# A change to a kernel

A Trainium2 kernel in raw Bass. Each change is traced through the code before it is run; then its result is given, and at the end why.

## The inputs

From the reference program:

~~~python
D_MODEL = 1024
BATCH = 1
SEQ = 512
DEPTH = 2
CHUNK = 64
N_A_LAYERS = DEPTH // 2
N_B_LAYERS = DEPTH - N_A_LAYERS
MIX_WIDTH = D_MODEL
MEM_TOKENS = 256
MEM_HEADS = 4
MEM_WIDTH = D_MODEL // 4
MEM_HEAD_DIM = MEM_WIDTH // MEM_HEADS
A_WIDTH = MIX_WIDTH - MEM_WIDTH
A_HEADS = 4
A_HEAD_DIM = A_WIDTH // A_HEADS
A_CONV = 4
B_HEAD_DIM = 64
B_HEADS = A_WIDTH // B_HEAD_DIM
B_WIDTH = B_HEADS * B_HEAD_DIM
BAND_CHUNKS = 9
BAND = BAND_CHUNKS * CHUNK
KV_PAD = BAND - CHUNK
MAX_REL = 128
REL_SIZE = MAX_REL + CHUNK
D_FF = ((8 * D_MODEL // 3 + 127) // 128) * 128
FFN_CONV = 3
A_IN = 4 * A_WIDTH + 2 * A_HEADS + MEM_WIDTH
B_IN = B_WIDTH + MEM_WIDTH
EPS = 1e-6
DEPTH_2 = 1
QBLOCK = 128
MIX_WIDTH_2 = D_MODEL
DIFF_HEADS = 4
DIFF_DH = 64
DIFF_VD = 2 * DIFF_DH
FOX_HEADS = 8
FOX_DH = 64
ROPE_THETA = 500000.0
ROPE_DIM = DIFF_DH // 4
D_FF_2 = ((8 * D_MODEL // 3 + 255) // 256) * 256
EPS_2 = 1e-5
NEG = -1e30
DIFF_QK_W = DIFF_HEADS * 2 * DIFF_DH
def setup_inputs(seed=0):
    out = dict(first_inputs(seed))
    for name, value in second_inputs(seed + 1).items():
        if name != "x":
            out[name + "_2"] = value
    return out
def setup_inputs(seed=0):
    import zlib
    import numpy as np
    out = dict(_drawn_inputs(seed))
    spreads = {}
    factors = {'a_conv_b': 5.89,
     'ffn_conv_b': 3.694,
     'norm1_g_2': 3.664,
     'lam_q1_2': 198.712,
     'lam_k1_2': 3.925,
     'lam_q2_2': 24.067,
     'subln_g_2': 14.808,
     'norm2_g_2': 4.481,
     'normf_g_2': 23.194,
     'lam_k2_2': 5.022}
    for name, (base, spread) in spreads.items():
        noise = np.random.default_rng([zlib.crc32(name.encode()), seed]).standard_normal(out[name].shape)
        drawn = base * np.exp(spread * noise) if base else spread * noise
        out[name] = __import__('jax').numpy.asarray(drawn.astype(out[name].dtype))
    for name, factor in factors.items():
        out[name] = (out[name] * factor).astype(out[name].dtype)
    return out
~~~

## The kernel

This version passes the check below. Parts that the changes do not touch are left out, as marked.

~~~python
from contextlib import ExitStack
from functools import partial
import numpy as np
import concourse.bass as bass
from concourse import mybir
F32 = mybir.dt.float32
F32R = mybir.dt.float32r
BF16 = mybir.dt.bfloat16
ALU = mybir.AluOpType
ACT = mybir.ActivationFunctionType
AX = mybir.AxisListType
NEG = -1e30
# ... lines 13 to 32 left out
OUT_OF = {0: "A", 1: "B", 2: "C"}
# ... lines 34 to 64 left out
def wino_plan(up, upo, gate, gateo, down, idx, i):
# ... lines 66 to 73 left out
    for role in dict.fromkeys(roles):
        if role[0] == "D":
            _, g, c = role
            k0, nk = group_tiles(g)
            ncl = CHUNK // nk
            piece = (down, idx, k0, 1, nk, ncl * c, ncl)
# ... lines 80 to 83 left out
        out.append(("part", (piece,), 0, 4, 0, 256, (i,) + role))
    k0, nk = group_tiles(5)
    out += [(down, idx, k0, nk, 512 * mg, 512, (i, "T", mg)) for mg in (0, 1)]
    return out
def ffn_plan(up, upo, gate, gateo, down, idx, i):
# ... lines 89 to 91 left out
    for j0, j1, ks in ((0, 6, ((0, 4), (4, 4), (8, 4))), (6, 11, ((12, 4), (16, 3), (19, 3)))):
        for j in range(j0, j1):
            out.append((gate, idx, 0, 8, gateo + 256 * j, 256))
            out.append((up, idx, 0, 8, upo + 256 * j, 256))
        for mg in range(2):
            for k0, nk in ks:
                out.append((down, idx, k0, nk, 512 * mg, 512))
    return out
def plan():
    u = [("mem_w_kv", 0, 0, 8, 0, 256), ("a_w_in", 0, 0, 8, 3080, 256), ("mem_w_kv", 0, 0, 8, 256, 256)]
    u += [("a_w_in", 0, 0, 8, 256 * j, 256) for j in (0, 3, 6, 1, 4, 7, 2, 5, 8, 9, 10, 11)]
    u += [("a_w_out", 0, 0, 8, 256 * j, 256) for j in range(4)]
    u += ffn_plan("ffn_w_up", 0, "ffn_w_up", DFF, "ffn_w_down", 0, 0)
    u += [("b_w_in", 0, 0, 8, 256 * j, 256) for j in range(4)]
    u += [("mem_w_kv", 1, 0, 8, 0, 256), ("mem_w_kv", 1, 0, 8, 256, 256)]
    u += [("w_kv", None, k0, 4, 768, 512) for k0 in (0, 4)]
    u += [("w_kv", None, 0, 8, 256 * j, 256) for j in (0, 1, 2, 5)]
    u += [("b_w_out", 0, 0, 8, 256 * j, 256) for j in range(4)]
    u += ffn_plan("ffn_w_up", 0, "ffn_w_up", DFF, "ffn_w_down", 1, 1)
# ... lines 111 to 117 stand in the diff
def last_part(n):
    return 1 if n > 1 else 3
UNITS = plan()
WOFF = [0]
for _u in UNITS:
    WOFF.append(WOFF[-1] + _u[3] * _u[5])
ROLE = {_u[6]: n for n, _u in enumerate(UNITS) if len(_u) > 6}
def chunk_list():
    chunks, items, seen = [], [], set()
    for n, u in enumerate(UNITS):
        role = u[6] if len(u) > 6 else None
        if role is None or role[1] == "T":
            items.append(("unit", n))
# ... lines 131 to 135 left out
        for key in dict.fromkeys(SEQUENCE[i]):
            c = {"key": (i,) + key, "i": i, "sum": None, "unit": None}
            if key[0] == "q":
                _, s, q = key
                parts = [ROLE[i, b, s] for b in BLOCKS[q]]
                if q in SUMS:
                    c["sum"] = {6: [(i, "q", s, 5)], 3: [(i, "q", s, 6)]}.get(q, []) + parts
                    c["place"] = {5: 0, 6: 1, 3: 0, 7: 1}[q]
                else:
                    c["unit"] = parts[0]
            else:
                c["unit"] = ROLE[(i, "D") + key[1:]]
            items.append(("chunk", len(chunks)))
            chunks.append(c)
    return chunks, items
CHUNKS, ITEMS = chunk_list()
CHUNK_AT = {c["key"]: n for n, c in enumerate(CHUNKS)}
def weight_places():
    at, before, held, pos = {}, {}, {}, 0
    for item in ITEMS:
        wide = 2 if item[0] == "unit" else 1
        pos += pos % wide
        at[item] = pos % W_SLOTS
        before[item] = []
        for x in range(pos, pos + wide):
            last = held.get(x % W_SLOTS)
            if last is not None and last not in before[item]:
                before[item].append(last)
# ... lines 164 to 167 left out
def raw_read_last():
    out = {}
    for at, (kind, x) in enumerate(ITEMS):
        if kind == "unit":
# ... lines 172 to 174 left out
        for n, when, key in ([(c["unit"], at, ("wl", "c", x))] if c["unit"] is not None else
                             [(y, at - 1.5, ("wg", "sum", x)) for y in c["sum"] if not isinstance(y, tuple)]):
            out[n] = max(out.get(n, (-1, None)), (when, key), key=lambda v: v[0])
    return out
def raw_places():
    last = raw_read_last()
    place, count, before = {}, {}, {}
    free, held, loads = [-6 + x for x in range(6)], [None] * 6, [0] * 6
    now = None
    for n, u in enumerate(UNITS):
        if u[0] == "part":
            if u[6][0] != now:
                now = u[6][0]
                for x in (4, 5):
                    free[x], held[x] = -1, ("out", OUT_OF[now], 0)
# ... lines 190 to 195 left out
        before[n] = [held[h] for h in halves if held[h] is not None]
# ... lines 197 to 202 left out
def columns():
    at, out = 0, {}
    for name, n in [("mix0", 8), ("mix1", 8), ("ffn0", 8), ("ffn1", 8), ("kv", 8), ("final", 8),
                    ("n1", 8), ("n2", 8), ("nf", 8), ("cw", 48), ("cb", 12), ("hg", 6),
# ... lines 207 to 213 left out
ON_ACT = {"memA": (), "memB": (), "band": (2,), "fox": (2,), "diff": (3, 2)}
def score_order(lay):
# ... lines 216 to 218 left out
    for x, t in seq:
        L, bi, off = at[t]
        out.append([x, t, L, (x, bi), off, (x, bi) not in [o[3] for o in out], False])
# ... lines 222 to 224 left out
def pairs_soft(stage):
    ps = []
    def some(kind, n, lay, sink, first):
        for m in range(n):
            ps.append({"kind": kind, "m": m, "lay": lay, "jlay": JF if lay is FULL256 else JL,
                       "sink": (sink, first + m), "p": len(ps), "order": score_order(lay),
                       "turned": (1,) if kind == "diff" else (0, 1)})
    if stage == "A":
        some("memA", 2, FULL256, "parts", 6)
    if stage == "B":
        some("memB", 2, FULL256, "parts", 6)
        some("band", 6, CAUSAL, "parts", 0)
    if stage == "C":
        some("diff", 4, CAUSAL, "od", 0)
        some("fox", 4, CAUSAL, "parts", 4)
# ... lines 240 to 248 left out
OUT_ORDER = {"A": ([6, 7, 0, 1, 2, 3, 5, 4], 5), "B": ([6, 7, 0, 1, 2, 3, 4, 5], 6),
             "C": ([4, 5, 0, 1, 2, 3, 6, 7], 6)}
NEXT_NORM = {"A": "ffn0", "B": "ffn1", "C": "n2"}
FFN_NORMS = ["ffn0", "ffn1", "n2"]
WINO_OF = {FFN_NORMS[i]: i for i in WINO}
STORES = ((0, 0, 2), (0, 2, 2), (0, 4, 2), (0, 6, 2), (1, 0, 2), (1, 2, 2), (1, 4, 2), (1, 6, 2))
def order():
    steps, done = [], set()
    deferred, waiting, norms, timed = [], [], [], []
    now = {"conv": 0, "unit": 0, "tile": None, "summed": 0}
    def put(*x):
        steps.append(x)
    def conv_ahead(end):
        while now["conv"] < len(ITEMS):
            item = ITEMS[now["conv"]]
            kind, n = item
            if (n if kind == "unit" else len(UNITS) - 1) >= end or any((b if b[0] == "chunk" else b[1]) not in done for b in W_BEFORE[item]):
                return
            if kind == "unit":
                for x in (0, 1):
                    put("conv", n, x)
            else:
                for c in range(now["summed"], min(n + 2, len(CHUNKS))):
                    if CHUNKS[c]["i"] == CHUNKS[n]["i"]:
                        if CHUNKS[c]["sum"]:
                            put("wsum", c)
                        now["summed"] = c + 1
                put("cconv", n)
            now["conv"] += 1
    def take(ahead=2):
        n = now["unit"]
        now["unit"] += 1
        conv_ahead(n + ahead)
        return n
    def convert_behind(gen):
        tiles = g_unit(*gen)
        next(tiles)
        conv_ahead(now["unit"] + 1)
        yield
        yield from tiles
    def g_unit(name, m0):
        n = take(1)
        act = "n1" if name in ("fq", "fk") else "kv"
        for c in (0, 128):
            m = m0 + c // 128
            put("fm", name, m, n, c, act, 512, "R")
            now["tile"] = ("lin", name, m)
            if c:
# ... lines 297 to 302 stand in the diff
    def sink(*x):
        put(*x)
        if x[0] == "conv_in":
            deferred.append(("silu", x[1], x[2]))
        if x[0] == "gate":
            timed.extend([[1, ("gates_later",)], [3, ("gates_sums",)], [4, ("gates_rest",)], [6, ("gate_columns",)], [7, ("m_rows",)]])
        if x[0] == "fg":
            timed.extend([[0, ("fg_later",)], [1, ("fg_rest",)], [3, ("rows",)]])
        if x[0] == "rope":
            timed.append([1, ("rope_later", x[1], x[2])])
    def tile_done(*x):
        if x:
            waiting.append(x)
        run_deferred()
        due = []
        for t in list(timed):
            t[0] -= 1
            if t[0] < 0:
                timed.remove(t)
                if t[1][0] == "rope_later":
                    put(*t[1])
                else:
                    due.append(t[1])
        if norms:
            step = norms.pop(0)
            if step:
                put(*step)
                if step[0] == "join_second":
                    deferred.append(("join_third",))
        if not norms:
            while waiting:
                sink(*waiting.pop(0))
        for step in due:
            put(*step)
# ... lines 337 to 341 left out
    def g_fm(nunits, acts, name, what, N=512, m0=0):
        m = m0
        for _ in range(nunits):
            n = take()
            for c in range(0, UNITS[n][5], 128):
                put("fm", name, m, n, c, acts, N, what)
                now["tile"] = ("lin", name, m)
                if c + 128 >= UNITS[n][5]:
                    done.add(n)
                tile_done(what, name, m)
                m += 1
                yield
    def g_tm(nunits, acts, name, what, ntt=4, u0=0):
        for un in range(u0, u0 + nunits):
            n = take()
            for t0 in range(0, ntt, 2):
                put("tm", name, t0, un, n, acts, what)
                now["tile"] = ("lin", name, t0, un)
                if t0 + 2 >= ntt:
                    done.add(n)
                tile_done(what, name, t0, un)
                yield
    def wide_rows(name, part):
        n = take()
        for t in range(4):
            put("wide_rows", name, part, t, n)
            if t == 3:
                done.add(n)
            if part:
                tile_done("wide", name, t)
            elif t % 2:
                tile_done()
            yield
    def fm(*a, **k):
        for _ in g_fm(*a, **k):
            pass
    def tm(*a, **k):
        for _ in g_tm(*a, **k):
            pass
    def fill(gens, n):
        while gens and n > 0:
            try:
                next(gens[0])
                n -= 1
            except StopIteration:
                gens.pop(0)
    def rstd(i, eps):
        norms.extend([None, ("rstd_rows", i, eps), None] if i in ("ffn0", "ffn1", "n2") else
                     [None, ("rstd_first", i, eps), ("rstd_second", i)])
    def mem_kv(name, between=None):
        fm(1, "mem" + name, "mk" + name, "mkcp", N=256)
        if between:
            conv_ahead(now["unit"] + 2)
            between()
        tm(1, "mem" + name, "mv" + name, "mvcp", ntt=2)
    def soft(stage, gens, per, before=None, between=None, after_probs=None):
        us = SOFT[stage]
        n = len(us)
        for p in range(n + 2):
            if before:
                before(p)
            early = p >= 2 and us[p - 2]["kind"] == "diff"
            if p < n:
                put("scores", stage, p)
            if early:
                put("values", stage, p - 2)
                put("od", stage, us[p - 2]["sink"][1], p - 2)
            if p < n:
                for x in (0, 1):
                    put("probs", stage, p, x)
            if after_probs:
                after_probs(p)
            if early:
                put("od_low", us[p - 2]["sink"][1])
            first, second = per(p)
            if p >= n:
                fill(gens, first)
            if p >= 2 and not early:
                put("values", stage, p - 2)
                put(us[p - 2]["sink"][0], stage, us[p - 2]["sink"][1], p - 2)
            if p < n:
                fill(gens, first)
            if between:
                between(p)
            if 1 <= p <= n and 0 in us[p - 1]["turned"]:
                put("turn", stage, p - 1, 0)
            fill(gens, second)
            if between:
                between(p)
            if 1 <= p <= n:
                put("turn", stage, p - 1, 1)
            if p < n:
                for x in (0, 1):
                    put("norm_p", stage, p, x)
    opened = []
    def out_first(stage):
        for u in range(2):
            n = take(2 if u == 0 else 1)
            for c in (0, 128):
                put("out_first", stage, 2 * u + c // 128, n, c)
                opened.append((n, c))
                yield
    def out_rest(stage, nrm):
# ... lines 445 to 447 left out
        while opened:
            n, c = opened.pop(0)
            put("out_rest", stage, m, n, c)
            if c:
                done.add(n)
                conv_ahead(n + 3)
            if m:
                for x in (0, 1) if m == 1 else (m,):
                    tile_done("res_norm", stage, x, nrm)
            m += 1
        for u in range(2, 4):
            n = take()
            for c in (0, 128):
                put("out_all", stage, m, n, c)
                if c:
                    done.add(n)
                tile_done("res_norm", stage, m, nrm)
                for x in T_SUMS.get(m, ()):
                    put(x[0], WINO_OF[nrm], x[1])
                m += 1
    def ffn_wino(i, end):
        late = []
        def used(key):
            done.add(("chunk", CHUNK_AT[key]))
# ... lines 472 to 474 left out
        def later(*groups, skip=0):
            for n, g in enumerate(groups):
                while len(late) <= n + skip:
                    late.append([])
                late[n + skip].extend(g)
        st = FFN_NORMS[i]
        def sum_ahead(i):
            c = now["summed"]
# ... lines 483 to 485 left out
            now["summed"] = c + 1
        def whole(name, m, n):
            put("fm", f"{name}{i}", m, n, 128 * (m % 2), st, 512, f"w{name}0")
# ... lines 489 to 578 left out
        for mg in (0, 1):
            n = ROLE[i, "T", mg]
            now["unit"] = n + 1
            conv_ahead(n + 2)
# ... lines 583 to 587 left out
            if (i, mg) == (2, 1):
                for h in (0, 1):
                    for mi in range(4):
                        put("wtail_half", h, mi, n)
                        for x in BEHIND_HALF.get((h, mi), ()):
                            put(*x)
                        put("res_half", h, 4 + mi)
            done.add(n)
        if end:
            rstd(end, 60)
    def ffn(i, acts, end):
# ... lines 599 to 602 left out
        for half, (j0, j1, ks) in enumerate(HALVES):
            for j in range(j0, j1):
                fm(1, acts, f"g{i}", "g", m0=2 * j)
                fm(1, acts, f"u{i}", "u", m0=2 * j)
            hread = now["tile"]
            if i == 2 and half:
                put("sqrt_table")
            for mg in range(2):
                k0 = 0
                for gi, nk in enumerate(ks):
                    n = take()
                    for mi in range(4):
                        put("down", i, half, mg, gi, mi, n, k0, nk)
                        if gi == 2:
                            put("res_ffn", i, half, 4 * mg + mi, hread if half else None)
                    done.add(n)
                    k0 += nk
# ... lines 620 to 626 left out
    done.add(0)
# ... lines 628 to 636 left out
    done.add(1)
    now["conv"] = now["unit"] = 2
    conv_ahead(3)
# ... lines 640 to 644 left out
    norms.append(("rstd_second", "mix0"))
    waiting.extend([("gate",), ("R", "qmA", 0), ("R", "qmA", 1)])
    def qk(j):
        return [g_fm(1, "mix0", "q", "conv_in", m0=2 * j), g_fm(1, "mix0", "k", "conv_in", m0=2 * j)]
    put("lam")
    def vA(j):
        return [g_tm(1, "mix0", "vA", "v", u0=j)]
    gens = qk(0) + vA(0) + qk(1) + vA(1) + qk(2) + vA(2) + [g_fm(3, "mix0", "o", "o")]
    fill(gens, 2)
    put("lam_later")
    def rows_out(p):
        conv_ahead(now["unit"] + 2)
# ... lines 657 to 660 left out
    soft("A", gens, lambda p: ((1, 2), (2, 1), (1, 2), (1, 0))[p], rows_out)
# ... lines 662 to 668 left out
    fill(gens, 2)
# ... lines 670 to 674 left out
    fill(gens, 2)
    put("m_sums", 0)
    fill(gens, 2)
# ... lines 678 to 683 left out
    fill(gens, 2)
    put("m_values", 2)
    put("m_values", 3)
    fill(gens, 1)
    put("m_den", 2)
    put("m_den", 3)
    fill(gens, 1)
# ... lines 691 to 693 left out
    fill(gens, 2)
# ... lines 695 to 698 left out
    fill(gens, 99)
# ... lines 700 to 707 left out
    ffn(0, "ffn0", "kv")
    put("sqrt_table", "kv")
    fm(1, "mix1", "qB", "R")
    put("fence", "kv")
    put("mem_load", "B")
    fm(2, "mix1", "qB", "R", m0=2)
    for i in range(4):
        put("mem_part", "B", i)
    fm(1, "mix1", "qmB", "R")
    rd = now["tile"]
    conv_ahead(now["unit"] + 2)
    for k in range(4):
        put("scaled", "kv", k, rd)
    def rest_of_kv():
        for k in range(4, 8):
            put("scaled", "kv", k, rd)
    mem_kv("B", rest_of_kv)
    for part in (0, 1):
        for _ in wide_rows("vB", part):
            pass
    gens = [convert_behind(("kB", 2 * j)) for j in range(3)] + [g_tm(1, "kv", "vB", "v", u0=2), out_first("B")]
    put("fence", "band")
# ... lines 730 to 735 left out
    soft("B", gens, lambda p: (1, 1) if p in (7, 8) else (1, 0), None, next_bias)
# ... lines 737 to 741 left out
    put("gate_weights", "C")
    ffn(1, "ffn1", None)
    norms.extend([None, ("join_first",), ("join_second",)])
    put("fence", "C")
    put("rope_load")
    put("chunk_bias")
    for i, _ in enumerate(g_fm(1, "n1", "dq", "rope")):
        if i == 0:
            put("gate_products", "C")
            waiting.append(("fg",))
    for _ in wide_rows("dv", 0):
        pass
    fm(1, "n1", "dq", "rope", m0=2)
    for i, _ in enumerate(g_fm(2, "n1", "dk", "rope")):
# ... lines 756 to 766 stand in the diff
                    (7, 0): [("od_spread", 0, 1)], (7, 1): [("od_spread", 2, 3)]}
    places = []
    def inverse(p):
        if p == 6:
            put("od_all")
    def between_C(p):
        places.append(p)
        here = places.count(p) - 1
        for step in after_values.get((p, here), []):
            put(*step)
# ... lines 777 to 783 stand in the diff
        put("res_last", "n2")
    ffn(2, "n2", None)
    put("store", 2)
    put("last_sums", 1)
    put("last_spread", 1)
    for j in range(3, 8):
        put("store", j)
    return steps
STEPS = order()
class Counts:
    def __init__(self):
        self.sems, self.n, self.value, self.latest, self.joined = {}, {}, {}, {}, {}
    def mark(self, engine, kind, *name):
        self.n[kind] = self.n.get(kind, 0) + 1
        self.value[(kind,) + name] = self.n[kind]
        self.latest[engine] = (kind, self.n[kind])
        return self.sems.get(kind), 1
# ... lines 801 to 809 left out
        kind, n = self.joined[(fence, engine)]
        return self.sems[kind], n
class Lane:
    def __init__(self, e):
        self.e, self.passed = e, {}
    def wait_ge(self, sem, value):
        if sem is not None and self.passed.get(sem.name, 0) < value:
# ... lines 817 to 824 left out
def program(nc, wall, xt, memt, colsd, biasd, consts, rope, gatew, out):
    ctx = ExitStack()
    with ctx:
# ... lines 828 to 905 left out
        vB = place("vB", [128, 4, 768])
# ... lines 907 to 919 left out
        fq, fmH = both("fq", [128, 4, 512], "fqr")
        fk, fmL = both("fk", [128, 4, 512], "fkr")
        dv = place("dv", [128, 4, 512])
        fv = place("fv", [128, 4, 512])
# ... lines 924 to 933 left out
        space["C"] = soft_space("C", 1280)
# ... lines 935 to 938 left out
        raw.append(place("raw2", [128, SLOT], offset=wino + 32768))
# ... lines 940 to 942 left out
        part = sq
# ... lines 944 to 962 left out
        s_part = [sem(f"part{i}") for i in range(2)]
# ... lines 964 to 966 left out
        s_first = [sem(f"first{i}") for i in range(3)] + [s_raw[RAW_AT[0]]]
        s_second = [sem(f"second{i}") for i in range(3)] + [s_raw[RAW_AT[1]]]
# ... lines 969 to 977 left out
        tiles_R = {"qmA": (qmA, 0.125), "kB": (kB, None), "qmB": (qmB, 0.125), "qB": (qB, 0.125),
                   "fq": (fq, 0.125), "fk": (fk, None)}
        tiles_v = {"vA": vA, "vB": vB, "dv": dv, "fv": fv}
# ... lines 981 to 983 left out
        parts_dst = {"A": lambda t: (MH_A[:, t - 6, :], ML_A[:, t - 6, :]),
                     "B": lambda t: ((MH_B[:, t - 6, :], ML_B[:, t - 6, :]) if t >= 6 else
                                     (mixH_B[:, t, :], mixL_B[:, t, :])),
                     "C": lambda t: ((fmH[:, t - 4, :], fmL[:, t - 4, :]) if t >= 4 else
# ... lines 988 to 992 left out
        def mixed_at(stage, k):
            if stage == "A" and k < 6:
                return ("mxH", k), ("mxL", k)
            if stage == "C" and k < 4:
                return ("odH", k), ("odL", k)
            return ("avH", stage, k), ("avL", stage, k)
        queries = {"memA": qmA, "memB": qmB, "band": qB, "diff": dq, "fox": fq}
        keys = {"memA": mkA, "memB": mkB, "band": kB, "diff": dk, "fox": fk}
        vals = {"memA": mvA, "memB": mvB, "band": vB, "diff": dv, "fox": fv}
        def soft_v(u, x, j):
            c = 128 * u["m"] + 64 * x
            return vals[u["kind"]][:, j, 128 * u["m"]:128 * u["m"] + 128] if u["kind"] == "diff" else (
                vals[u["kind"]][:, j, c:c + 64])
        def soft_qk_at(u):
            m = u["m"]
            return {"memA": [("linR", "qmA", m), ("mkv", "mkA", m)], "memB": [("linR", "qmB", m), ("mkv", "mkB", m)],
                    "band": [("linR", "qB", m), ("linR", "kB", m)], "diff": [("rope", "dq", m), ("rope", "dk", m)],
                    "fox": [("linR", "fq", m), ("linR", "fk", m)]}[u["kind"]]
        def soft_v_at(u):
# ... lines 1012 to 1022 stand in the diff
            if u["kind"] == "diff":
                return chunk_bias[:, 512 - L:512]
            return CB[x][:, 0:L]
        def soft_P(u, x):
            stage = {"memA": "A", "diff": "C", "fox": "C"}.get(u["kind"], "B")
            i = 2 * (u["p"] % 2) + x
            return space[stage][0][i], space[stage][2][:, i, :]
        def soft_P_free(stage, p, x):
            u = SOFT[stage][p - 2]
            if x not in u["turned"]:
                return "nrD", stage, p - 2, 1, u["lay"][-1][0]
            return "tr", stage, p - 2, x, u["jlay"][-1][2]
# ... lines 1035 to 1050 left out
        def weights(n, nk):
            x = W_AT["unit", n] // 2
# ... lines 1053 to 1058 left out
        def chunk_src(c):
# ... lines 1060 to 1062 left out
            return unit_raw(c["unit"])
# ... lines 1064 to 1076 left out
        drains = {"wg0": "wg", "wu0": "wg", "mkcp": "mkv", "mvcp": "mkv", "R": "linR", "conv_in": "cvin", "o": "linR",
                  "v": "vev", "g": "fg", "u": "fz", "rope": "ropeU"}
        BANK, FREED = {}, {}
        def normed(st, k):
            return ("hH", st, k), ("hL", st, k)
        od_sq = sq + [acc, diag]
        def tensor(e):
            w, mark = Lane(e), partial(ev.mark, "pe")
            turns, drained = list(range(8)), [None] * 8
            def bank(name, drain, hold=False):
                b = turns.pop(0)
                if not hold:
                    turns.append(b)
# ... lines 1090 to 1097 left out
            def act_at(a, k):
# ... lines 1099 to 1102 left out
                return normed(a, k)
# ... lines 1104 to 1110 left out
            def spread(what, b, before, key, c0=4):
                w.wait_ge(*at("rcol", "n1" if what == "join" else what))
# ... lines 1113 to 1117 left out
            def out_part(stage, b, n, c, ks, key, alone=False):
                seq = list(range(8)) if alone else OUT_ORDER[stage][0]
                W = weights(n, 8)
                for k in ks:
# ... lines 1122 to 1125 left out
                    for i, (ww, x) in enumerate(((W[0], H), (W[0], L), (W[1], H))):
# ... lines 1127 to 1129 left out
            for what, *a in STEPS:
# ... lines 1131 to 1136 left out
                elif what == "mk_first":
# ... lines 1138 to 1140 left out
                    for k in range(8):
# ... lines 1142 to 1144 left out
                        for m in (0, 1):
                            for i, (ww, x) in enumerate(((W[0], mHA), (W[0], mLA), (W[1], mHA))):
                                mm = e.matmul(ps[bs[m]][:, 0:256], ww[:, k, 128 * m:128 * m + 128], x[:, k, :],
                                              start=(k == 0 and i == 0), stop=(k == 7 and i == 2))
                            if k == 7:
                                mm.then_inc(*mark("lin", "mkA", m))
                    FREED["unit", n] = ("lin", "mkA", 1)
                elif what == "qm_first":
# ... lines 1153 to 1155 left out
                    for k in range(8):
                        w.wait_ge(*at(*weights_at(n, k)))
                        for x in normed("mix0", k):
                            w.wait_ge(*at(*x))
                        for m in (0, 1):
                            for i, (ww, x) in enumerate(((W[0], hH), (W[0], hL), (W[1], hH))):
                                mm = e.matmul(ps[bs[m]][:, :], ww[:, k, 128 * m:128 * m + 128], x[:, k, :],
                                              start=(k == 0 and i == 0), stop=(k == 7 and i == 2))
                            if k == 7:
                                mm.then_inc(*mark("lin", "qmA", m))
                    FREED["unit", n] = ("lin", "qmA", 1)
# ... lines 1167 to 1182 left out
                elif what == "fm":
                    name, m, n, c, act, N, kind = a
                    W = weights(n, 8)
                    H, L = acts.get(act, (hH, hL))
# ... lines 1187 to 1189 left out
                    for k in range(8):
# ... lines 1191 to 1193 left out
                        for i, (ww, x) in enumerate(((W[0], H), (W[0], L), (W[1], H))):
                            mm = e.matmul(ps[b][:, 0:N], ww[:, k, c:c + 128], x[:, k, 0:N],
                                          start=(k == 0 and i == 0), stop=(k == 7 and i == 2))
                    mm.then_inc(*mark("lin", name, m))
                    FREED["unit", n] = ("lin", name, m)
                elif what == "tm":
                    name, t0, un, n, act, kind = a
                    W = weights(n, 8)
                    H, L = acts.get(act, (hH, hL))
                    b, before = bank((name, t0, un), (drains[kind], name, t0, un))
                    if before:
                        w.wait_ge(*at(*before))
                    for t in (t0, t0 + 1):
                        o = ps[b][:, (t - t0) * 256:(t - t0) * 256 + 256]
                        for k in range(8):
# ... lines 1209 to 1211 left out
                            for i, (ww, x) in enumerate(((W[0], H), (W[1], H), (W[0], L))):
                                mm = e.matmul(o, x[:, k, t * 128:t * 128 + 128], ww[:, k, :],
                                              start=(k == 0 and i == 0), stop=(k == 7 and i == 2))
                    mm.then_inc(*mark("lin", name, t0, un))
                    FREED["unit", n] = ("lin", name, t0, un)
                elif what == "wide_rows":
                    name, part, t, n = a
                    W = weights(n, 4)
                    if not part:
                        b, before = bank((name, t), ("vev", name, t), hold=True)
                        if before:
                            w.wait_ge(*at(*before))
                    b = BANK[(name, t)]
# ... lines 1225 to 1231 stand in the diff
                                          start=(k == 0 and i == 0), stop=(k == 7 and i == 2))
                    mm.then_inc(*mark("lin", name, part, t))
                    FREED["unit", n] = ("lin", name, part, t)
                    if part:
                        turns.append(b)
                elif what == "last_sums":
                    h = a[0]
                    b, before = bank(("rs", "last", h), ("rsq", "last", h))
                    if before:
                        w.wait_ge(*at(*before))
                    parts = ((acc, ("accD", "last", 6, h)), (sq[1], ("sqA", "last", 7, h)))
                    if h:
                        parts = ((acc, ("accD", "last", 5, h)), (sq[0], ("sqA", "last", 6, h)), parts[1])
# ... lines 1245 to 1250 left out
                elif what == "last_spread":
                    h = a[0]
                    b, before = bank(("R", "last", h), None)
# ... lines 1254 to 1258 left out
                    mm.then_inc(*mark("spread", "last", h))
# ... lines 1260 to 1271 left out
                elif what == "rstd_second":
                    b, before = bank(("R", a[0]), ("Rsb", a[0]))
                    spread(a[0], b, before, ("spread", a[0]))
                elif what == "join_first":
# ... lines 1276 to 1278 left out
                    w.wait_ge(*at("accD", "n1", 7))
                    sums(b, acc, 0, ("sums", "n1"))
                    w.wait_ge(*at("acc2", 7))
                    sums(b, acc2, 4, ("sums", "join"))
                elif what == "join_second":
                    b, before = bank(("R", "n1"), ("Rsb", "n1"))
                    spread("n1", b, before, ("spread", "n1"))
                elif what == "join_third":
                    b, before = bank(("R", "join"), ("Rsb", "join"))
                    spread("join", b, before, ("spread", "join"), 32)
# ... lines 1289 to 1309 left out
                elif what == "scores":
                    stage, p = a
                    u = SOFT[stage][p]
                    masked = u["kind"] == "fox"
# ... lines 1314 to 1351 left out
                elif what == "values":
# ... lines 1353 to 1363 left out
                    for n, (j, L, bi, off) in enumerate(sorted(u["jlay"])):
# ... lines 1365 to 1390 left out
                elif what == "m_values":
# ... lines 1392 to 1395 left out
                    for t0 in (0, 2):
                        for un in range(192 * hd // 256, (192 * hd + 191) // 256 + 1):
                            w.wait_ge(*at("vev", "vA", t0, un))
                    for n, (t, r, c0) in enumerate(pieces(hd)):
# ... lines 1400 to 1446 left out
                elif what == "down":
                    i, half, mg, gi, mi, n, k0, nk = a
# ... lines 1449 to 1458 left out
                    first, end = 2 if last else 0, 1 if (i, half, m, gi) == (2, 1, 7, 1) else 2
# ... lines 1460 to 1504 left out
                elif what == "wd":
                    i, g, part = a
                    c = CHUNK_AT[i, "d", g, part]
                    k0, nk = group_tiles(g)
# ... lines 1509 to 1528 left out
                elif what == "wtail":
                    i, mg, gi, mi, n, ks = a
                    m = 4 * mg + mi
                    k0, nk = group_tiles(5)
# ... lines 1533 to 1548 left out
                elif what == "wtail_half":
                    h, mi, n = a
                    k0, nk = group_tiles(5)
# ... lines 1552 to 1599 left out
        def scalar(e):
            w, mark = Lane(e), partial(ev.mark, "act")
            for what, *a in STEPS:
# ... lines 1603 to 1612 left out
                elif what == "conv":
# ... lines 1614 to 1623 left out
                    e.activation(WH[W_AT["unit", n] // 2][:, c], unit_raw(n)[:, c], ACT.Copy).then_inc(
                        *mark("wh", n, x))
                elif what == "cconv":
# ... lines 1627 to 1629 left out
                    else:
                        w.wait_ge(*loaded(CHUNKS[c]["unit"]))
# ... lines 1632 to 1645 left out
                elif what == "wt7":
                    i = a[0]
                    w.wait_ge(*at("wg", "t", 7, i, 3))
                    w.wait_ge(*at("lin", f"u{i}", 2 * WHOLE[i] - 1))
# ... lines 1650 to 1674 left out
                elif what == "wx":
                    i, g, ms = a
                    for m in ms:
# ... lines 1678 to 1681 left out
                        e.activation(part[m % 2][:, :], ps[BANK["wd", i, g, m]][:, :], ACT.Copy).then_inc(
# ... lines 1683 to 1767 left out
                elif what == "rstd_second":
                    w.wait_ge(*at("spread", a[0]))
                    for x in R_USED[a[0]]:
                        w.wait_ge(*at(*x))
                    e.activation(Rsb[:, :], ps[BANK[("R", a[0])]][:, :], ACT.Copy).then_inc(*mark("Rsb", a[0]))
                elif what in ("mkcp", "mvcp"):
                    w.wait_ge(*at("lin", *a))
# ... lines 1775 to 1826 left out
                elif what == "wide":
                    name, t = a
                    w.wait_ge(*at("lin", name, 1, t))
                    w.wait_ge(*at("rcol", RCOL_OF[name]))
                    e.activation(tiles_v[name][:, t, 0:512], ps[BANK[(name, t)]][:, :], ACT.Copy,
                                 scale=small[:, 4 + t:5 + t]).then_inc(*mark("vev", name, t))
                elif what == "v":
                    name, t0, un = a
                    w.wait_ge(*at("lin", name, t0, un))
                    w.wait_ge(*at("rcol", RCOL_OF[name]))
                    p = ps[BANK[(name, t0, un)]]
                    if name == "vA":
                        for i in range(2):
                            for n, (_, c, size, o) in enumerate([v for v in V_PARTS if v[0] == un]):
                                last = i == 1 and c + size == 256
                                e.activation(vA[:, t0 + i, o:o + size], p[:, 256 * i + c:256 * i + c + size],
                                             ACT.Copy, scale=small[:, 4 + t0 + i:5 + t0 + i]).then_inc(
                                    *(mark("vev", name, t0, un) if last else mark("vevh", name, t0, un, i, n)))
                        continue
                    for i in range(2):
                        e.activation(tiles_v[name][:, t0 + i, 256 * un:256 * un + 256], p[:, 256 * i:256 * i + 256],
                                     ACT.Copy, scale=small[:, 4 + t0 + i:5 + t0 + i]).then_inc(
# ... lines 1849 to 1990 left out
                elif what == "join_first":
                    w.wait_ge(*at("sums", "join"))
                    e.activation(small[:, 0:4], ps[BANK[("rs", "join")]][:, 0:4], ACT.Sqrt, bias=small[:, 60:61],
                                 scale=1.0 / 1024).then_inc(*mark("rsq", "n1"))
# ... lines 1995 to 1997 left out
                elif what == "join_second":
                    w.wait_ge(*at("spread", "n1"))
                    for x in R_USED["n1"]:
                        w.wait_ge(*at(*x))
                    e.activation(Rsb[:, :], ps[BANK[("R", "n1")]][:, :], ACT.Copy).then_inc(*mark("Rsb", "n1"))
                elif what == "join_third":
                    w.wait_ge(*at("spread", "join"))
                    e.activation(acc2[:, :], ps[BANK[("R", "join")]][:, :], ACT.Copy).then_inc(*mark("Rsb", "join"))
# ... lines 2006 to 2022 left out
                elif what == "cum":
                    h = a[0]
                    w.wait_ge(s_rows if ev.sems else None, 16)
                    if h >= 2:
                        w.wait_ge(*at("sxb", "C", 3 + h // 2, h % 2, 1))
# ... lines 2028 to 2031 left out
                elif what == "od":
                    _, hd, i = a
                    w.wait_ge(*at("pv", "C", i))
                    e.activation(dq[:, hd, :], ps[BANK[("v", "C", i)]][:, :], ACT.Copy, scale=2.0 ** -40).then_inc(
# ... lines 2036 to 2043 left out
        def vector(e):
# ... lines 2045 to 2055 left out
            def add_square(m):
                w.wait_ge(*at("sqA", "n1", m))
# ... lines 2058 to 2063 left out
                if m > 1:
                    w.wait_ge(*at("accD", "n1", m - 1))
                e.tensor_tensor(acc[:, :], acc[:, :], sq[m % 2][:, :], ALU.add).then_inc(*mark("accD", "n1", m))
            for what, *a in STEPS:
# ... lines 2068 to 2135 left out
                elif what == "wg0":
                    name, m = a
                    i, st, u = int(name[1]), m // 2, m % 2
                    w.wait_ge(*at("lin", name, m))
# ... lines 2140 to 2154 left out
                elif what == "wy0":
                    i, st = a
                    R = Rsb[:, :].rearrange("p (o t) -> p o t", o=1).broadcast_to([128, 2, 512])
                    w.wait_ge(*at("wsilu", "one", i, st))
                    w.wait_ge(*at("wsilu", i, st))
                    e.tensor_tensor(yz[:, :, :], yz[:, :, :], R, ALU.mult).then_inc(*mark("wg", "y", i, st))
                elif what == "wu0":
                    name, m = a
                    i, st, u = int(name[1]), m // 2, m % 2
                    w.wait_ge(*at("lin", name, m))
# ... lines 2165 to 2187 left out
                elif what == "wgr":
# ... lines 2189 to 2192 left out
                    R = Rsb[:, :].rearrange("p (o t) -> p o t", o=1).broadcast_to([128, 2, 512])
                    e.tensor_tensor(gs[:, :, :], gs[:, :, :], R, ALU.mult).then_inc(*mark("wg", "r", i, st))
# ... lines 2195 to 2213 left out
                elif what == "wy":
                    i, st = a
                    R = Rsb[:, :].rearrange("p (o t) -> p o t", o=1).broadcast_to([128, 2, 512])
                    w.wait_ge(*at("wsilu", i, st))
                    e.tensor_tensor(yz[:, :, :], yz[:, :, :], R, ALU.mult).then_inc(*mark("wg", "y", i, st))
# ... lines 2219 to 2272 left out
                elif what == "join_first":
                    p = ps[BANK[("rs", "join")]]
                    w.wait_ge(*at("rsq", "n1"))
# ... lines 2276 to 2334 left out
                elif what == "R":
                    name, m = a
                    dst, scale = tiles_R[name]
                    w.wait_ge(*at("lin", name, m))
                    w.wait_ge(*at("Rsb", R_OF[name]))
                    times_R(dst[:, m, :], ps[BANK[(name, m)]][:, :], scale).then_inc(*mark("linR", name, m))
                elif what == "o":
                    name, m = a
                    w.wait_ge(*at("lin", name, m))
# ... lines 2344 to 2347 left out
                elif what == "conv_in":
# ... lines 2349 to 2351 left out
                    w.wait_ge(*at("lin", name, m))
# ... lines 2353 to 2355 left out
                    w.wait_ge(*at("lin", "mvA", 0, 0))
# ... lines 2357 to 2391 left out
                elif what == "norm_p":
# ... lines 2393 to 2395 left out
                    second = u["kind"] == "diff" and x == 1
# ... lines 2397 to 2499 left out
                elif what == "g":
# ... lines 2501 to 2503 left out
                    w.wait_ge(*at("lin", name, m))
# ... lines 2505 to 2516 left out
                elif what == "u":
                    name, m = a
                    i = int(name[1])
                    w.wait_ge(*at("lin", name, m))
# ... lines 2521 to 2556 left out
                elif what == "gg":
                    e.tensor_tensor(gg[:, 0:8], col("final", 0, 8), col("n1", 0, 8), ALU.mult).then_inc(*mark("gg", 0))
# ... lines 2559 to 2568 left out
                elif what == "lam_later":
# ... lines 2570 to 2572 left out
                    w.wait_ge(*at("lamD", "diff"))
                    e.tensor_scalar(small[:, 12:13], small[:, 12:13], -0.2, None, ALU.add).then_inc(
                        *mark("lamD", "neg"))
                elif what == "fg":
                    w.wait_ge(*at("glin", "C"))
                    w.wait_ge(*at("Rsb", "n1"))
# ... lines 2579 to 2596 left out
                elif what == "rope":
                    name, m = a
                    w.wait_ge(*at("lin", name, m))
                    w.wait_ge(*at("Rsb", "n1"))
# ... lines 2601 to 2616 left out
                elif what == "x_final":
                    k = a[0]
                    w.wait_ge(*at("Rsb", "join"))
                    w.wait_ge(*at("hL", "n1", k))
                    w.wait_ge(*at("sqA", "n1", k))
# ... lines 2622 to 2645 left out
                elif what == "store":
                    h, k, n = STORES[a[0]]
                    w.wait_ge(*at("spread", "last", h))
# ... lines 2649 to 2652 left out
                    p = ps[BANK[("R", "last", h)]][:, 0:256]
                    R = p.rearrange("p (o t) -> p o t", o=1)
                    e.tensor_tensor(o, o, R.broadcast_to([128, top - k, 256]), ALU.mult).then_inc(
# ... lines 2656 to 2660 left out
        def gpsimd(e):
            w, mark = Lane(e), partial(ev.mark, "pool")
            for what, *a in STEPS:
                if what == "start":
# ... lines 2665 to 2668 left out
                    for n, (c, size) in enumerate(V_ONES):
# ... lines 2670 to 2742 left out
                elif what == "wx":
                    i, g, ms = a
                    for m in ms:
                        w.wait_ge(*at("wcopy", "x", i, g, m))
                        e.dma_start(X[:, m, :], part[m % 2][:, :], accum_op=ALU.add).then_inc(s_part[m % 2], 16)
# ... lines 2748 to 2780 left out
        def sync(e):
# ... lines 2782 to 2799 left out
            for n in range(2, len(UNITS)):
                for name, m in ROPE_AT.get(n, []):
# ... lines 2802 to 2813 left out
                e.dma_start(o[:, k:k + n, c], X[:, k:k + n, c]).then_inc(s_out, 16)
            w.wait_ge(s_out if ev.sems else None, 16 * len(STORES))
        R_OF = {"qmA": "mix0", "kB": "kv", "qmB": "mix1", "qB": "mix1", "fq": "n1", "fk": "n1"}
        RCOL_OF = {"vA": "mix0", "vB": "kv", "dv": "n1", "fv": "n1"}
        FFN_NORM = ["ffn0", "ffn1", "n2"]
        FFN_NEXT = ["kv", "n1", "last"]
        SQ_LAST = {"mix0": "D", "ffn0": "P", "kv": "P", "ffn1": "P", "n2": "P", "last": "D"}
        R_OF["qmB"] = R_OF["qB"] = "kv"
        ACC_USED = {"ffn0": ("sums", "mix0"), "kv": ("sums", "ffn0"), "ffn1": ("sums", "kv"),
                    "n1": ("sums", "ffn1"), "n2": ("odsum",), "last": ("sums", "n2")}
        R_USED = {"mix0": [], "ffn0": [("linR", "o", 5)],
                  "kv": [("wg", "r", 0, 10), ("wg", "y", 0, 10)], "ffn1": [("linR", "kB", 5)],
                  "n1": [("wg", "r", 1, 10), ("wg", "y", 1, 10)], "n2": [("linR", "fk", 3)],
# ... lines 2827 to 2833 stand in the diff
        CONV_SEQ = [(n, 2 * j + i) for j in range(3) for n in ("q", "k") for i in range(2)]
        CONV_BEFORE = {x: (("accD", "mix0", 7) if i < 2 else ("cvD",) + CONV_SEQ[i - 2] + (3,))
                       for i, x in enumerate(CONV_SEQ)}
        ROPE_SEQ = [(n, m) for n in ("dq", "dk") for m in range(4)]
        ROPE_BEFORE = {x: ([] if i < 2 else [("ropeC",) + ROPE_SEQ[i - 2], ("rope",) + ROPE_SEQ[i - 2]])
                       for i, x in enumerate(ROPE_SEQ)}
        ROPE_AT, n = {}, 0
        for what, *a in STEPS:
            if what == "conv":
                n = a[0] + (a[1] == last_part(a[0])) - 1
            elif what == "rope":
                ROPE_AT.setdefault(n + 1 + NRAW, []).append((a[0], a[1]))
        OD_BEFORE = {0: [("accD", "n1", 6), ("acc2", 6)], 1: [("accD", "n1", 7), ("acc2", 7)], 2: [("sums", "n1")],
                     3: [("spread", "join")]}
        def norm_at(stage, u, x):
            p, on_act = u["p"], () if u["kind"] == "diff" and x else ON_ACT[u["kind"]]
# ... lines 2850 to 2874 left out
def shape_constants():
# ... lines 2876 to 2886 left out
    C, S = np.ones((128, 512), np.float32), np.zeros((128, 512), np.float32)
    for b in (0, 8, 64, 72):
        C[b:b + 8] = np.cos(ang)
        S[b:b + 8] = np.sin(ang) if b % 64 else -np.sin(ang)
    return consts, np.concatenate([C, S], 1)
def kernel(**inputs):
# ... lines 2893 to 2896 left out
    for u in plan():
        for name, idx, k0, step, nk, c0, ncl in u[1] if u[0] == "part" else [u[0:3] + (1,) + u[3:6]]:
            w = z[name] if idx is None else z[name][idx]
            w = w.reshape(-1, 128, w.shape[1])[k0:k0 + step * (nk - 1) + 1:step, :, c0:c0 + ncl]
            parts.append(w.transpose(1, 0, 2).reshape(128, nk * ncl))
# ... lines 2902 to 2907 left out
    got = {
        "mix0": pk(z["norm_mix_g"][0]), "mix1": pk(z["norm_mix_g"][1]), "ffn0": pk(z["norm_ffn_g"][0]),
        "ffn1": pk(z["norm_ffn_g"][1]), "kv": pk(z["kv_norm_g"]), "final": pk(z["final_g"]),
        "n1": pk(z["norm1_g_2"][0]), "n2": pk(z["norm2_g_2"][0]), "nf": pk(z["normf_g_2"]),
# ... lines 2912 to 2922 left out
    gates = [w.reshape(8, 128, 8).transpose(1, 0, 2).reshape(128, 64)
             for w in (z["a_w_in"][0][:, 3072:3080], z["w_in_2"][0][:, 3072:3080])]
# ... lines 2925 to 2933 left out
    args = [nc.dram_tensor("in_" + n, a.shape, F32, kind="ExternalInput").ap() for n, a in arrays.items()]
    args.append(nc.dram_tensor("out_y", (128, 4096), F32, kind="ExternalOutput").ap())
# ... lines 2936 to 2939 left out
~~~

## The check

Each version is built for the chip and then run in the instruction-level simulator with its race detector on. The run must end, and the outputs must be finite and agree with the reference within bounds. A version can fail by a data race, a semaphore race, a deadlock, NaN or inf, wrong values, a read of memory that it has not written, or a refusal by the build. The simulator fills memory that was never written with NaN and refuses most reads of bytes that still belong to an earlier tile.

## Change 1, to the kernel above

~~~diff
--- before.py
+++ after.py
@@ -111,7 +111,8 @@
     u += [("w_in_2", 0, 0, 8, 0, 256), ("w_in_2", 0, 0, 4, 1024, 512)]
     u += [("w_in_2", 0, 0, 8, 256 * j, 256) for j in (1, 2, 3)]
     u += [("w_in_2", 0, 4, 4, 1024, 512)]
-    u += [("w_in_2", 0, 0, 8, 256 * j, 256) for j in (6, 8, 10, 7, 9, 11)]
+    u += [("w_in_2", 0, k0, 4, 2560, 512) for k0 in (0, 4)]
+    u += [("w_in_2", 0, 0, 8, 256 * j, 256) for j in (6, 8, 7, 9)]
     u += [("w_out_2", 0, 0, 8, 256 * j, 256) for j in range(4)]
     u += ffn_plan("w_up_2", 0, "w_gate_2", 0, "w_down_2", 0, 2)
     return u
@@ -297,6 +298,20 @@
                 done.add(n)
             tile_done("R", name, m)
             yield
+    def two_units(first, second, m0):
+        units = []
+        for m in (m0, m0 + 1):
+            for x, name in enumerate((first, second)):
+                if m == m0:
+                    units.append(take(1))
+                put("fm", name, m, units[x], 128 * (m - m0), "n1", 512, "R")
+                now["tile"] = ("lin", name, m)
+                if m > m0:
+                    done.add(units[x])
+                tile_done("R", name, m)
+                if x == 0:
+                    conv_ahead(now["unit"] + 1)
+                yield
     def run_deferred():
         while deferred:
             put(*deferred.pop(0))
@@ -756,11 +771,11 @@
         put("x_final", i)
     for i, _ in enumerate(wide_rows("dv", 1)):
         put("x_final", 4 + i)
+    for part in (0, 1):
+        for _ in wide_rows("fv", part):
+            pass
     run_deferred()
-    gens = []
-    for j in range(2):
-        gens += [convert_behind(("fq", 2 * j)), convert_behind(("fk", 2 * j)),
-                 g_tm(1, "n1", "fv", "v", u0=j)]
+    gens = [convert_behind(("fq", 0)), convert_behind(("fk", 0)), two_units("fq", "fk", 2)]
     put("fence", "fox")
     gens.append(out_first("C"))
     after_values = {(5, 1): [("od_two",)], (6, 0): [("od_root",)], (6, 1): [("od_mask",)],
@@ -777,7 +792,7 @@
         if 3 <= p < 7 and here == 0:
             put("cum", 2 * (p - 3))
             put("cum", 2 * (p - 3) + 1)
-    soft("C", gens, lambda p: {4: (1, 0), 5: (1, 0), 6: (1, 0), 7: (1, 0), 8: (1, 1), 9: (1, 1)}.get(p, (1, 1)),
+    soft("C", gens, lambda p: (0, 0) if p == 7 else (1, 1) if p in (6, 8, 9) else (1, 0),
          None, between_C, inverse)
     out_rest("C", "n2")
     if 2 in WINO:
@@ -1012,11 +1027,11 @@
             kind = u["kind"]
             if kind in ("memA", "memB"):
                 return [("mkv", "mv" + kind[-1], 0, 0)]
-            if kind == "diff":
-                return [("vev", "dv", t) for t in range(4)]
+            if kind in ("diff", "fox"):
+                return [("vev", {"diff": "dv", "fox": "fv"}[kind], t) for t in range(4)]
             if kind == "band" and u["m"] < 4:
                 return [("vev", "vB", t) for t in range(4)]
-            return [("vev", {"band": "vB", "fox": "fv"}[kind], t0, u["m"] // 2) for t0 in (0, 2)]
+            return [("vev", "vB", t0, u["m"] // 2) for t0 in (0, 2)]
         def soft_bias(u, x, L):
             if u["kind"] == "band":
                 return bias[(2 * u["m"] + x) % 4][:, 512 - L:512]
@@ -1225,7 +1240,7 @@
                     for kx in range(4):
                         k = 4 * part + kx
                         w.wait_ge(*at(*weights_at(n, kx)))
-                        for x in normed({"dv": "n1", "vB": "kv"}[name], k):
+                        for x in normed({"dv": "n1", "vB": "kv", "fv": "n1"}[name], k):
                             w.wait_ge(*at(*x))
                         for i, (ww, x) in enumerate(((W[0], hH), (W[1], hH), (W[0], hL))):
                             mm = e.matmul(ps[b][:, :], x[:, k, t * 128:t * 128 + 128], ww[:, kx, :],
@@ -2827,7 +2842,7 @@
                   "last": [("fg", "g2", 21), ("fy", 2, 21)]}
         RCOL_USED = {"mix0": [], "ffn0": [("vev", "vA", 2, 2), ("spread", "mix0")], "kv": [("spread", "ffn0")],
                      "ffn1": [("vev", "vB", 2, 2), ("spread", "kv")], "n1": [("spread", "ffn1")],
-                     "n2": [("vev", "fv", 2, 1), ("spread", "n1")], "last": [("spread", "n2")]}
+                     "n2": [("vev", "fv", 3), ("spread", "n1")], "last": [("spread", "n2")]}
         SQ_USED = {("ffn0", 1): [("cvD", "k", 5, 3)], ("ffn0", 2): [("cvD", "k", 4, 3)],
                    ("ffn1", 1): [("accP", "kv", 7)], ("ffn1", 2): [("accP", "kv", 6)],
                    ("n2", 1): [("odspread", 3)], ("n2", 2): [("odD", "t")]}
~~~

### Trace

1. Hunks in order.
 - Plan: units (6, 8, 10, 7, 9, 11) become two 4-tile by 512-column units at column 2560, then (6, 8, 7, 9).
 - New `two_units`: interleaves the second fq and fk units, two weight slots held together.
 - Stage C: `wide_rows("fv", 0/1)` runs before `run_deferred()` and `put("fence", "fox")`. `gens` loses the fv `g_tm`.
 - `soft("C")`: new fill counts.
 - `soft_v_at`: fox waits on `("vev", "fv", t)`, four keys.
 - PE `wide_rows`: `"fv": "n1"` is added to the norm map.
 - `RCOL_USED["n2"]`: becomes `("vev", "fv", 3)`.

2. Plan against consumers. The old fv units were j = 10 and 11, columns 2560 to 3071. The new units start at 2560 and are 512 wide, k0 = 0 and 4. Each holds 4*512 = 2048 elements, as 8*256 does, so `WOFF` steps and slot sizes are unchanged. Six units stay six. Consumption is fv part 0, fv part 1, fq(6), fk(8), then `two_units` takes 7 as "fq" and 9 as "fk". fq is columns 1536 to 2047 and fk 2048 to 2559. The order of `take` matches the plan.

3. `kernel()` packs from `plan()` with `w.reshape(-1, 128, ...)[k0:...]`. For k0 = 4, nk = 4 it picks rows 512 to 1023. PE reads `k = 4 * part + kx` and `ww[:, kx, :]`. These agree, and start is at part 0, kx 0. The start line itself, `start=(k == 0 and i == 0), stop=(k == 7 and i == 2)`, gives one group per bank across both parts.

4. Banks for fv. Part 0 does `turns.pop(0)` with hold four times, part 1 does `turns.append(b)`. Does fv find four banks? After dv part 1 all eight are in `turns`; the first four popped are those that were free while dv was held. Their drain keys come from `drained` and PE waits `before`. While fv holds four, four remain for any timed step. Each fv output is `ps[b][:, :]`, 512 fp32, exactly one bank. ACT's "wide" waits `("lin", name, 1, t)`, incremented on the final matmul of part 1. No read meets an unfinished group.

5. Evacuation of fv. `tiles_v["fv"]` is [128, 4, 512], and "wide" writes `[:, t, 0:512]`, so all is covered for t = 0..3. The scale is `small[:, 4+t:5+t]` after `rcol` of `RCOL_OF["fv"] = "n1"`, which dv's wide evacuation already needed. The marks are `("vev", "fv", t)`, the names that `soft_v_at` returns and `drained` expects. Do all four get emitted? Part 1 calls `tile_done("wide", "fv", t)`. `norms` held only `[None, join_first, join_second]`, long consumed by the dq tiles, so `waiting` is flushed at once.

6. Waits for the removed names. Fox and `RCOL_USED` change to the new keys; band keeps `("vev", "vB", t0, m//2)` for m 4 and 5, its `g_tm` with u0=2. `("vev", "fv", 3)` is the last ACT evacuation; scalar issues t = 0..3 in order, and the ScalarE queue is strict FIFO per the Trainium skill's PSUM page. Whether an omitted table still names an old fv key cannot be read; no printed line does.

7. `two_units` by hand, fq unit = n, fk unit = n+1. Trip m=2, x=0: `take(1)` converts through n, PE computes fq 2, then `conv_ahead(n + 2)` converts n+1. Trip m=2, x=1: `take(1)` gives n+1, fk 2. Trip m=3, x=0: columns 128 to 255 of n, `done.add(n)`, then `conv_ahead(n + 3)` converts output unit 0 if its slot's holders are done. Trip m=3, x=1: fk 3, `done.add(n+1)`.
 Can n+1 fail to be converted? Even with only two weight slots, its holder would be n-1, the first fk unit, done at its second tile. `W_BEFORE` therefore cannot block it, and two live units suffice. `out_first` then takes n+2 with both predecessors done.

8. Conversion over unread weights? In `g_unit`, `done.add(n)` follows the `put("fm", ...)` of the second tile; `two_units` keeps that order. `FREED["unit", n]` is overwritten by each fm, ending at `("lin", name, 3)`. For n this is fq 3, for n+1 fk 3. The last reader is named in both cases.

9. Fill counts. The generators yield 2 + 2 + 4 + 4 = 12. Counts: p0..p5 one each (6), p6 two, p7 zero, p8 two, p9 two, total 12. No step is dropped.
 Order: p0 fq0, p1 fq1, p2 fk0, p3 fk1, p4 fq2, p5 fk2, p6 fq3 then fk3, p8 and p9 output tiles.
 Scores for fox m stand at the head of p = 4+m. Fox 0 at p4 needs fq0, fk0: made at p0, p2. Fox 1 at p5 needs tiles 1: p1, p3. Fox 2 at p6 needs tiles 2: p4, p5. Fox 3 at p7 needs tiles 3: p6. Each "R" step is put before the scores that wait on it, so no backward cycle forms.

10. Norm reuse. `R_USED["n2"]` names `("linR", "fk", 3)`. The new final "R" step is still fk 3; fq 3 precedes it on the Vector queue. That list remains an upper bound on readers of `Rsb`.

11. fq shares storage with `fmH`, and fk with `fmL`. Now fq3 is written as late as p6. Fox 0's part step is also at p6, writing `fmH[:, 0, :]`. If fmH has equal or smaller elements, index 0 lies in tile 0's bytes, while the new writes are to tile 3. Tile 0's scores ran at p4. Fox 3's part comes at p9, after its scores at p7. No overlap with unread data follows from the later fills.

12. The fence. Formerly fv was first written after `put("fence", "fox")`; now "wide" fv precedes it. Does fv lie over bytes still read by rope or gate work? The placement lines around it (907 to 919 and 924 to 933) and the fence's waiters are left out. The printed `fv = place("fv", [128, 4, 512])` carries no explicit offset and directly follows dv, which is written with only fence "C" before it. vB is likewise written wide before its stage's "band" fence. These show a plausible arrangement but do not close the address question; this remains the largest risk.

13. Do the h tiles survive? fv reads `normed("n1", k)` for all eight k, before fq and fk read the same. The reads move earlier, and the n2 rewrite starts only in `out_rest`. The rope transfers keyed by `ROPE_AT` follow conversion position; every rope step was put before the fv units, and the look-ahead of `take()` in dv part 1 is unchanged.

14. Weighing. Unit order, shapes, bank holding, mark names, fill totals and score readiness all agree. The riskiest new access is ACT's early write of fv before fence "fox". Its sources close through `("lin", "fv", 1, t)`, but its bytes rest on omitted placement. No printed line gives a failure, so the forecast is a pass, with a data race on fv's storage as the main alternative.

Verdict before the run: it passes the check (chance of passing: 70 in 100).

### Result

The version passed the check. It also gave the right result on a Trainium2 chip.

## Why change 1 passed

A near version deadlocked:

~~~text
DeadlockException: Deadlock detected!
simulate(): machine quiescent with 22 timeline(s) still parked — deadlock:
  core 0 I-15832: parked on SemWait { wait: SyncWait { sync_type: semaphore, id: 184, ant_name: Some("s_avH"), wait_mode: sem_ge_imm, wait_value: Some(12), wait_reg: None }, receive_overhead_ns: 12 }
  core 0 I-2693: parked on SemWait { wait: SyncWait { sync_type: semaphore, id: 154, ant_name: Some("s_tr"), wait_mode: sem_ge_imm, wait_value: Some(71), wait_reg: None }, receive_overhead_ns: 8 }
[cut]
~~~

From that version to this one:

~~~diff
--- before.py
+++ after.py
@@ -299,4 +299,18 @@
             tile_done("R", name, m)
             yield
+    def two_units(first, second, m0):
+        units = []
+        for m in (m0, m0 + 1):
+            for x, name in enumerate((first, second)):
+                if m == m0:
+                    units.append(take(1))
+                put("fm", name, m, units[x], 128 * (m - m0), "n1", 512, "R")
+                now["tile"] = ("lin", name, m)
+                if m > m0:
+                    done.add(units[x])
+                tile_done("R", name, m)
+                if x == 0:
+                    conv_ahead(now["unit"] + 1)
+                yield
     def run_deferred():
         while deferred:
@@ -762,7 +776,5 @@
             pass
     run_deferred()
-    gens = []
-    for j in range(2):
-        gens += [convert_behind(("fq", 2 * j)), convert_behind(("fk", 2 * j))]
+    gens = [convert_behind(("fq", 0)), convert_behind(("fk", 0)), two_units("fq", "fk", 2)]
     put("fence", "fox")
     gens.append(out_first("C"))
@@ -781,5 +793,5 @@
             put("cum", 2 * (p - 3))
             put("cum", 2 * (p - 3) + 1)
-    soft("C", gens, lambda p: (1, 1) if p in (4, 5) else (1, 0),
+    soft("C", gens, lambda p: (0, 0) if p == 7 else (1, 1) if p in (6, 8, 9) else (1, 0),
          None, between_C, inverse)
     out_rest("C", "n2")
~~~

The tightest place is the first `out_first("C")` step. `"C": ([4, 5, 0, 1, 2, 3, 6, 7], 6)` makes it read parts 4 and 5 first. Part 5 is fox unit p = 5; `soft` puts its `values` and `parts` at p = 7.

The lambda keeps this right. Fills at p0 to p5 are one each, p6 two, p7 none, so the eight fq/fk tiles end at p6 and output tiles run at p8 and p9. `two_units` makes that possible: fq 2 and fk 2 come at p4 and p5, before fox 2's scores at p6; tiles 3 come at p6, before scores at p7.

The near version filled two at p4 and p5. Its eight tiles ended at p5, so output tile 0 fell at p6, after `values` of unit 4 but before those of unit 5. PE then waits for a part whose `values` stand later in its own stream.

The message fits: avH counts 2 parts in A, 8 in B, then part 4 as 11 and part 5 as 12, the value awaited. The marking lines are left out, so this count is inferred from `mixed_at`. The `s_tr` wait is likely a follower. The deciding rule comes from the code: a step's producer must precede it in `STEPS` where both use PE.

The trace in hindsight. The forecast was right. Step 9 came closest: its 12 fills, and output tiles at p8 and p9, recount correctly. It tested only scores against fq/fk tiles, though; no step set `out_first` against fox parts 4 and 5, the place where the near version locked. One detail of step 5 is false: the two dq tiles take only `None` and `join_first` from `norms`, and `join_second` goes at the second row tile of dv part 0. `norms` is still empty long before fv, so its conclusion stands. Step 12 rested on left-out placement lines and left fv's early write open; the simulator pass settles that for its run, and the separate chip run gave the right result. Step 4 leaned on the omitted bank code, and step 6 on unseen tables; the pass settles both in the simulator.

To carry over. When fill counts or generator order change in an interleaved schedule, place each filled step at its p and check every operand's producer, including the accumulation order of early output tiles such as `OUT_ORDER`, and not only the scores that read the filled tiles.
